# A change to a kernel

A Trainium2 kernel in Tile. Each change is traced through the code before it is run; then its result is given, and at the end why.

## The inputs

From the reference program:

~~~python
D_MODEL = 1024
BATCH = 1
SEQ = 256
DEPTH = 1
CHUNK = 64
Q_BLOCK = 128
EPS = 1e-6
MLA_HEADS = 8
QK_NOPE = 64
QK_ROPE = 32
QK_HEAD = QK_NOPE + QK_ROPE
V_HEAD = 64
Q_LORA = 256
KV_LORA = 128
ROPE_THETA = 10000.0
LRU_WIDTH = 1024
LRU_BLOCKS = 8
LRU_BW = LRU_WIDTH // LRU_BLOCKS
CONV_WIDTH = 4
LRU_C = 8.0
PEER_HEADS = 8
N_KEYS = 128
N_EXPERTS = N_KEYS * N_KEYS
PEER_DKEY = 256
PEER_HALF = PEER_DKEY // 2
PEER_TOPK = 16
TOKEN_BLOCK = 128
IN_COLS = Q_LORA + KV_LORA + QK_ROPE + 2 * LRU_WIDTH + 2 * D_MODEL
IN_SPLITS = [Q_LORA, Q_LORA + KV_LORA, Q_LORA + KV_LORA + QK_ROPE,
             Q_LORA + KV_LORA + QK_ROPE + LRU_WIDTH,
             Q_LORA + KV_LORA + QK_ROPE + 2 * LRU_WIDTH]
N_HEADS_ATTN = 8
HEAD_DIM = 64
ATTN_WIDTH = N_HEADS_ATTN * HEAD_DIM
MOBA_BLOCK = 256
MOBA_TOPK = 3
Q_CHUNK = 32
ROPE_THETA_2 = 500000.0
ROT_DIM = HEAD_DIM // 4
CONV_WIDTH_2 = 512
CONV_K = 3
N_BRANCH = 2
N_GROUPS = 4
EXPERTS_PER_GROUP = 8
TOPK_IN_GROUP = 2
N_MOD = 6
def setup_inputs(seed=0):
    out = dict(first_inputs(seed))
    for name, value in second_inputs(seed + 1).items():
        if name != "x":
            out[name + "_2"] = value
    return out
def setup_inputs(seed=0):
    import zlib
    import numpy as np
    out = dict(_drawn_inputs(seed))
    spreads = {}
    factors = {'norm1_g': 6.223,
     'q_a_norm_g': 8.0,
     'kv_a_norm_g': 8.0,
     'q_norm_g': 8.0,
     'k_norm_g': 8.0,
     'conv_b': 4.096,
     'b_rg': 8.0,
     'b_ig': 7.972,
     'norm2_g': 15.865,
     'g_norm1_2': 5.715,
     'g_norm2_2': 28.944,
     'g_q_2': 64.0,
     'g_k_2': 64.0,
     'conv_b_2': 64.0,
     'b_rg_2': 64.0,
     'b_re_2': 64.0}
    for name, (base, spread) in spreads.items():
        noise = np.random.default_rng([zlib.crc32(name.encode()), seed]).standard_normal(out[name].shape)
        drawn = base * np.exp(spread * noise) if base else spread * noise
        out[name] = __import__('jax').numpy.asarray(drawn.astype(out[name].dtype))
    for name, factor in factors.items():
        out[name] = (out[name] * factor).astype(out[name].dtype)
    return out
~~~

## The kernel

This version passes the check below. Parts that the changes do not touch are left out, as marked.

~~~python
import contextlib
import itertools
import math
import numpy as np
import concourse.bass as bass
from concourse import mybir
F32 = mybir.dt.float32
F32R = mybir.dt.float32r
F16 = mybir.dt.float16
I32 = mybir.dt.int32
U32 = mybir.dt.uint32
AF = mybir.ActivationFunctionType
ALU = mybir.AluOpType
AX = mybir.AxisListType
PSUM = bass.MemoryType.PSUM
P = 128
T = 256
D = 1024
NC = 8
# ... lines 20 to 25 left out
def _cols(v):
    return np.ascontiguousarray(np.asarray(v).reshape(-1, P).T)
def _layout(i):
    f = {k: np.asarray(v) for k, v in i.items()}
    a = {}
# ... lines 31 to 37 stand in the diff
        off += c.shape[1]
        cols.append(c)
    for name in ("conv_w", "conv_w_2"):
        w = f[name][0]
        c = np.concatenate([_cols(w[k]) for k in range(w.shape[0])], axis=1)
        COLS[name] = (off, c.shape[1])
        off += c.shape[1]
# ... lines 45 to 62 stand in the diff
    a["w_in"] = tiled(w_in[:, 416:], 512)
    a["w_up"] = np.concatenate([tiled(f["w_uq"][0], 768)[0], f["w_ukv"][0]], axis=1)
    a["w_gate"] = np.concatenate(
        [f["w_rg"][0].transpose(1, 0, 2).reshape(P, -1), f["w_ig"][0].transpose(1, 0, 2).reshape(P, -1)], axis=1)
    a["w_o_attn"] = tiled(f["w_o_attn"][0], 1024)[0]
    a["w_o_lru"] = tiled(f["w_o_lru"][0], 512)
# ... lines 69 to 78 stand in the diff
    a["w_o"] = tiled(f["w_o_2"][0], 512)
    a["w_r"] = tiled(np.concatenate([f["w_rg_2"][0], np.zeros((D, 4), np.float32), f["w_re_2"][0]], axis=1), 40)[0]
    for n in ("w1", "w3"):
        w = f[n + "_2"][0].reshape(8, 4, 4, 2, P, 512)
        a[n] = w.transpose(0, 2, 4, 3, 1, 5).reshape(32, P, 4 * D)
    w = f["w2_2"][0].reshape(8, 4, 4, P, D)
    a["w2"] = w.transpose(0, 2, 3, 1, 4).reshape(32, P, 4 * D)
    consts, off = [], 0
    def put(name, c):
        nonlocal off
        c = np.broadcast_to(np.asarray(c, np.float32), (P, c.shape[-1]))
        CONSTS[name] = (off, c.shape[1])
# ... lines 91 to 93 left out
    put("ident", np.eye(P))
    put("ones", np.ones((P, P)))
    masks = [np.where((r[None, :] // 64) <= (r[:, None] // 64), 0.0, NEG), np.where(r[None, :] <= r[:, None], 0.0, NEG),
             r[:, None] < r[None, :]]
    masks = [m.astype(np.float32) for m in masks]
    put("eps", np.full((1, 1), EPS))
    put("iota", np.arange(P)[None, :].astype(np.float32))
    inv = np.float32(1.0) / (np.float32(10000.0) ** (np.arange(0, 32, 2, dtype=np.float32) / np.float32(32)))
    put("inv_freq", inv[None, :].astype(np.float32))
    inv2 = np.float32(500000.0) ** (-np.arange(0, 16, 2, dtype=np.float32) / np.float32(16))
    ang = np.arange(T, dtype=np.float32)[:, None] * inv2[None, :].astype(np.float32)
    put("cos2", np.cos(ang).astype(np.float32).reshape(2, P, 8).transpose(1, 0, 2).reshape(P, 16))
# ... lines 106 to 112 stand in the diff
def _rsqrt(nc, k, src, scale, y, v, t):
    nc.scalar.activation(y, src, AF.Abs_reciprocal_sqrt, bias=k.const("eps"), scale=scale)
    nc.vector.tensor_scalar(v, src, scale, EPS, ALU.mult, ALU.add)
    nc.vector.scalar_tensor_tensor(t, y, -0.5, y, ALU.mult, ALU.mult)
    nc.vector.tensor_tensor(t, t, v, ALU.mult)
    nc.vector.scalar_tensor_tensor(y, t, 1.5, y, ALU.add, ALU.mult)
# ... lines 119 to 125 stand in the diff
    def col(name, j=0, n=None):
        o, w = COLS[name]
        return k.cols[:, o + j:o + (w if n is None else j + n)]
    def const(name):
        o, w = CONSTS[name]
# ... lines 131 to 137 stand in the diff
    def slot(n):
        return k.arena[:, n * 4 * D:(n + 1) * 4 * D] if n < 8 else k.more[n - 8]
    ring = itertools.chain((3, 4, 5, 6, 0, 7) * 2, (3, 4), itertools.cycle((8, 5, 6, 2, 0, 7, 3, 4, 1, 9)))
    ahead = {}
    def load2(name, g=None):
        if (name, g) not in ahead:
            src = ap[name] if g is None else ap[name][g]
            ahead[name, g] = slot(next(ring))[:, :src.shape[1]]
            nc.sync.dma_start(ahead[name, g], src)
        return ahead[name, g]
    k.load2 = load2
    k.next2 = lambda: slot(next(ring))
    k.slot = slot
# ... lines 151 to 178 stand in the diff
    _warm(nc, k)
    for c in range(NC):
        if c % 2:
            nc.scalar.activation(sq[:, c, :], k.xT[:, c, :], AF.Square)
        else:
            nc.vector.tensor_tensor(sq[:, c, :], k.xT[:, c, :], k.xT[:, c, :], ALU.mult)
        nc.tensor.matmul(acc[:, :T], k.ones, sq[:, c, :], start=c == 0, stop=c == NC - 1)
    _rsqrt(nc, k, acc[:, :T], 1.0 / D, y, v, t)
    return y
def _modulate(nc, k, gain, mod, s_shift, s_scale, sq, tmp, hi, lo, y=None):
    A = tmp[:, 3 * T:3 * T + NC]
    nc.vector.scalar_tensor_tensor(A, mod[:, 8 * s_scale:8 * s_scale + 8], 1.0, gain, ALU.add, ALU.mult)
    if y is None:
        y = _stats(nc, k, sq, tmp)
    for c in range(NC):
        sh = mod[:, 8 * s_shift + c:8 * s_shift + c + 1]
        nc.vector.scalar_tensor_tensor(sq[:, c, :], k.xT[:, c, :], A[:, c:c + 1], y, ALU.mult, ALU.mult)
        nc.scalar.activation(hi[:, c, :], sq[:, c, :], AF.Identity, bias=sh)
        nc.vector.scalar_tensor_tensor(lo[:, c, :], sq[:, c, :], sh, hi[:, c, :].bitcast(F32), ALU.add, ALU.subtract)
def _warm(nc, k):
    nc.scalar.activation(k.warm, k.xT[:, 0, 0:1], AF.Abs_reciprocal_sqrt, bias=k.const("eps"), scale=0.0)
def _halves(tc, nc, pool, w):
    a, n = w.shape[1:]
    hi, lo = (pool.tile([P, D], F32R, name=t, tag=t)[:, :a * n].rearrange("p (a n) -> p a n", a=a) for t in ("wh", "wl"))
    with tc.high_priority(offset=AHEAD):
        nc.scalar.copy(hi, w)
        nc.vector.tensor_tensor(lo, w, hi.bitcast(F32), ALU.subtract)
    return hi, lo
def _cols3(tc, nc, pool, w, rh, rl, outs):
    wh, wl = _halves(tc, nc, pool, w)
    kc = w.shape[1]
    for j, out in enumerate(outs):
        cs = slice(j * P, (j + 1) * P)
        for c in range(kc):
            nc.tensor.matmul(out, wh[:, c, cs], rh[:, c, :], start=c == 0, stop=False)
            nc.tensor.matmul(out, wh[:, c, cs], rl[:, c, :], start=False, stop=False)
            nc.tensor.matmul(out, wl[:, c, cs], rh[:, c, :], start=False, stop=c == kc - 1)
def _rows3(tc, nc, pool, w, hh, hl, outs):
    for cp in range(4):
        wh, wl = _halves(tc, nc, pool, w[:, 2 * cp:2 * cp + 2, :])
        for tb, out in enumerate(outs):
# ... lines 220 to 250 left out
        per = 512 // nk
        for g in range(8 // per):
            b = k.pa.tile([P, 512], F32, name="pa", tag="pa")
# ... lines 254 to 263 left out
        sm = pool.tile([P, 8], F32, name="att_sm", tag="att_sm")
# ... lines 265 to 272 left out
            o = k.pa.tile([P, 512], F32, name="pa", tag="pa")
            b = k.pa.tile([P, 512], F32, name="pa", tag="pa")
# ... lines 275 to 287 left out
            b = k.pa.tile([P, 512], F32, name="pa", tag="pa")
# ... lines 289 to 292 left out
def _rope_tables(nc, k, pool, pos):
# ... lines 294 to 297 left out
    for tb in range(2):
# ... lines 299 to 306 left out
    c2 = float(np.float32(np.floor((2 * math.pi - c1) * 2.0 ** 21) / 2.0 ** 21))
# ... lines 308 to 315 left out
    nc.scalar.activation(cos, ang, AF.Sin, scale=0.5)
# ... lines 317 to 319 left out
def _softplus_cols(nc, k, pool):
# ... lines 321 to 323 left out
    e, s, s2, a, z = tl("sp_e"), tl("sp_s"), tl("sp_s2"), tl("sp_a"), tl("sp_z")
    nc.scalar.activation(a, lam, AF.Abs)
    nc.scalar.activation(e, a, AF.Exp, scale=-1.0)
# ... lines 327 to 339 left out
def _front1(tc, nc, ap, k):
    ps, pa = k.ps, k.pa
    def bank(pool=None):
        return (pool or ps).tile([P, 512], F32, name="pa" if pool is pa else "ps", tag="pa" if pool is pa else "ps")
    def flat(t):
        return t.rearrange("p a t -> p (a t)")
    with (
        tc.tile_pool(name="f1a", bufs=1) as one,
        tc.tile_pool(name="f1b", bufs=2) as two,
    ):
        ring = itertools.cycle((5, 6, 7))
        def load(name, g=None):
            src = ap[name] if g is None else ap[name][g]
            w = k.slot(next(ring))[:, :src.shape[1]]
            nc.sync.dma_start(w, src)
            return w
        def wpiece(name, g):
            return load(name, g).rearrange("p (c n) -> p c n", c=NC)
        nc.sync.dma_start(k.cols, ap["cols"])
        pos = one.tile([P, 2], I32, name="pos_i")
# ... lines 360 to 371 stand in the diff
        _ada_load(nc, load, csr, b, 0, range(4))
# ... lines 373 to 379 stand in the diff
        wup = k.slot(3)
        nc.sync.dma_start(wup[:, :2560], ap["w_up"])
        wuq = wup[:, :1536].rearrange("p (c n) -> p c n", c=2)
        wukv = wup[:, 1536:2560]
        attnT = wup[:, :4 * T].rearrange("p (c t) -> p c t", c=4)
        vv = [wup[:, 2560 + 512 * t:3072 + 512 * t].rearrange("p (h e) -> p h e", h=8) for t in range(2)]
        wg = k.slot(1)[:, 2048:].rearrange("p (a n o) -> p a n o", a=2, n=8)
        nc.sync.dma_start(wg.rearrange("p a n o -> p (a n o)"), ap["w_gate"])
        masks = one.tile([P, P], F32, name="chunkmask")
        nc.sync.dma_start(masks, ap["masks"][:, :P])
        hh, hl = k.hr[:, :8, :], k.hr[:, 8:, :]
# ... lines 391 to 395 left out
        qT, kT = qk16[:96, :8, :], qk16[:96, 8:, :]
# ... lines 397 to 405 left out
        for tb in range(2):
            tsl = slice(tb * P, (tb + 1) * P)
# ... lines 408 to 411 left out
            nc.vector.scalar_tensor_tensor(jk[:, :256], pr[:, :256], 1.0 / 256, pr[:, :256], ALU.mult, ALU.mult,
                                           accum_out=ss[:, 0:1])
            nc.vector.scalar_tensor_tensor(jk[:, 256:384], pr[:, 256:384], 1.0 / 128, pr[:, 256:384], ALU.mult, ALU.mult,
                                           accum_out=ss[:, 1:2])
# ... lines 416 to 422 left out
                nc.vector.tensor_scalar(cqT[:, j, tsl], b[:, j * P:(j + 1) * P], k.col("q_a_norm_g", j, 1), None, ALU.mult)
            nc.vector.tensor_scalar(ckT[:, tsl], b[:, 256:384], k.col("kv_a_norm_g"), None, ALU.mult)
# ... lines 425 to 431 left out
            for g in range(2):
                b = bank(pa)
                nc.tensor.matmul(b, ckT[:, tsl], wukv[:, g * 512:(g + 1) * 512], start=True, stop=True)
                bv = b.rearrange("p (h e) -> p h e", h=4)
# ... lines 436 to 517 left out
        for g in range(2):
            w = wpiece("w_o_lru", g)
            for q in range(2):
                b = proj(w, q, rh, rl)
                m = 4 * g + 2 * q
                t = two.tile([P, 512], F32, name="yt", tag="proj")
                nc.vector.tensor_tensor(t, flat(gm[:, 8 + m:10 + m, :]), b, ALU.mult)
                nc.vector.tensor_tensor(t, t, flat(gm[:, m:m + 2, :]), ALU.add)
                nc.scalar.copy(flat(yh[:, m:m + 2, :]), t)
                nc.vector.tensor_tensor(flat(yl[:, m:m + 2, :]), t, flat(yh[:, m:m + 2, :]).bitcast(F32), ALU.subtract)
        for g in range(2):
            w = wpiece("w_out", g)
            for q in range(2):
                b = proj(w, q, yh, yl)
                for j in range(2):
# ... lines 533 to 646 stand in the diff
            best = scratch([8, 16])
            pos = scratch([8, 16], U32)
            c2 = [scratch([T]) for _ in range(2)]
            for h in range(8):
                if h % 4 == 0:
                    hs = slice(h, h + 4)
                    yield nc.vector.tensor_tensor(cand[:, hs], m[:, hs, 0, :, None].to_broadcast([P, 4, 16, 16]),
                                                  m[:, hs, 1, None, :].to_broadcast([P, 4, 16, 16]), ALU.add), 1.1
                ch = cand[:, h].rearrange("p a b -> p (a b)")
                yield nc.vector.max(best[:, h, :8], ch), 0.33
                yield nc.vector.max_index(pos[:, h, :8], best[:, h, :8], ch), 0.33
                yield nc.vector.match_replace(c2[h % 2], best[:, h, :8], ch, -3.0e38), 0.33
                yield nc.vector.max(best[:, h, 8:], c2[h % 2]), 0.33
# ... lines 660 to 676 stand in the diff
                yield nc.vector.tensor_copy(pf, pa), 0.15
                for h in (0, 4):
                    hs = slice(h, h + 4)
                    yield nc.vector.tensor_tensor(pick[:, hs], pf[:, hs, :, None].to_broadcast([P, 4, 16, 16]),
# ... lines 681 to 761 stand in the diff
        return (pool or ps).tile([P, 512], F32, name="pa" if pool is pa else "ps", tag="pa" if pool is pa else "ps")
    def flat(t):
        return t.rearrange("p a t -> p (a t)")
    with (
        tc.tile_pool(name="f2a", bufs=1) as one,
        tc.tile_pool(name="f2b", bufs=2) as two,
    ):
        load = k.load2
        def wpiece(name, g):
            return load(name, g).rearrange("p (c n) -> p c n", c=NC)
        room = k.extra.tile([P, 4 * D], F32, name="room", tag="ring")
        causal = room[:, 3584:3712]
        nc.sync.dma_start(causal, ap["masks"][:, P:2 * P])
        hh, hl = k.hr[:, :8, :], k.hr[:, 8:, :]
# ... lines 776 to 778 left out
        qT, kT = big[:64, :8, :], big[:64, 8:, :]
# ... lines 780 to 789 left out
        for tb in range(2):
# ... lines 791 to 808 left out
        for q in range(2):
# ... lines 810 to 815 left out
            bc = proj(wc, q, hh, hl)
# ... lines 817 to 866 left out
    k.before = pool.tile([P, P], F16, name="before")
# ... lines 868 to 872 left out
    b = k.pa.tile([P, 512], F32, name="pa", tag="pa")
# ... lines 874 to 882 left out
        k.xtok = [[k.ps.tile([P, 512], F32, name="ps", tag="ps") for _ in range(2)] for _ in range(2)]
        k.lg = k.pa.tile([P, 512], F32, name="pa", tag="pa")
    for c in (2 * q, 2 * q + 1):
        for tb in range(2):
# ... lines 887 to 889 left out
def _moe(tc, nc, ap, k, out):
    ps = k.ps
    with (
        tc.tile_pool(name="moa", bufs=1) as one,
        tc.tile_pool(name="mod", bufs=1, space=bass.MemoryType.DRAM) as dram,
    ):
        k.more = [(k.extra, one)[n].tile([P, 4 * D], F32, name=f"ring{n}", tag="ring") for n in range(2)]
        iota = k.const("iota")
        def small(shape, name, dt=F32):
# ... lines 899 to 914 left out
        for tb in range(2):
# ... lines 916 to 922 left out
        for tb in range(2):
# ... lines 924 to 932 left out
        for tb in range(2):
# ... lines 934 to 939 left out
        b = k.pa.tile([P, 512], F32, name="pa", tag="pa")
# ... lines 941 to 948 left out
        sl = slq[:, 0]
# ... lines 950 to 961 left out
                pick = one.tile([P, P], F32, name="pick", tag=f"c{tb + 1}")
# ... lines 963 to 965 left out
                b = k.pa.tile([P, 512], F32, name="pa", tag="pa")
# ... lines 967 to 989 left out
            b = k.pa.tile([P, 512], F32, name="pa", tag="pa")
# ... lines 991 to 1007 left out
            b = ps.tile([P, 512], F32, name="ps", tag="ps")
# ... lines 1009 to 1013 left out
        left = dram.tile([8, 4 * T], F32, name="left")
        def load(name, g):
            w = k.load2(name, g)
            return w.rearrange("p (c e n) -> p c e n", c=2, e=4) if name != "w2" else w.rearrange("p (e n) -> p e n", e=4)
        xg = gather(0)
        for q in range(8):
            ab = []
            for name in ("w1", "w3"):
                b = ps.tile([P, 512], F32, name="ps", tag="ps")
# ... lines 1023 to 1038 left out
            b = ps.tile([P, 512], F32, name="ps", tag="ps")
# ... lines 1040 to 1045 left out
            y = [ps.tile([P, 512], F32, name="ps", tag="ps") for _ in range(2)]
# ... lines 1047 to 1056 left out
            else:
                for h in range(2):
                    for f0 in (0, 2):
                        w = k.next2().rearrange("p (f e n) -> p f e n", f=2, e=4)
                        for f in range(2):
                            src = ap["w2"][4 * q + f0 + f].rearrange("p (e n) -> p e n", e=4)[:, :, h * 512:(h + 1) * 512]
# ... lines 1063 to 1067 left out
                b = k.pa.tile([P, 512], F32, name="pa", tag="pa")
# ... lines 1069 to 1079 left out
        with tc.If(n > CAP):
# ... lines 1081 to 1083 left out
                    b = ps.tile([P, 512], F32, name="ps", tag="ps")
# ... lines 1085 to 1090 left out
            with tc.For_i(0, 8, 1) as q:
                wt = k.slot(2)[:, :4 * T].rearrange("p (e t) -> p e t", e=4)
                nc.sync.dma_start(wt.rearrange("p e t -> p (e t)"), left[bass.ds(q, 1), :].to_broadcast([P, 4 * T]))
                for e in range(4):
                    wts = {}
                    for name, s0 in (("w1", 3), ("w3", 4), ("w2", 5)):
                        w = k.slot(s0)
                        for cp in range(4):
                            src = ap[name][bass.ds(4 * q + cp, 1)]
# ... lines 1100 to 1107 left out
                    for f in range(4):
                        b = ps.tile([P, 512], F32, name="ps", tag="ps")
                        for i, name in enumerate(("w1", "w3")):
                            for c in range(NC):
                                nc.tensor.matmul(b[:, i * T:(i + 1) * T], wts[name][:, c, f * P:(f + 1) * P], hT[:, c, :],
                                                 start=c == 0, stop=c == NC - 1)
                        nc.scalar.activation(hd[:, f, :], b[:, :T], AF.Silu)
                        nc.vector.tensor_tensor(hd[:, f, :], hd[:, f, :], b[:, T:], ALU.mult)
                    for c in range(NC):
                        b = ps.tile([P, 512], F32, name="ps", tag="ps")
                        for f in range(4):
                            nc.tensor.matmul(b[:, :T], wts["w2"][:, f, c * P:(c + 1) * P], hd[:, f, :], start=f == 0, stop=f == 3)
                        t = k.slot(7)[:, c * T:(c + 1) * T]
                        nc.vector.tensor_tensor(t, b[:, :T], wt[:, e, :], ALU.mult)
                        nc.vector.scalar_tensor_tensor(k.xT[:, c, :], t, k.mod2[:, 40 + c:41 + c], k.xT[:, c, :],
                                                       ALU.mult, ALU.add)
            nc.sync.dma_start(out, k.xT.rearrange("p c t -> p (c t)"))
# ... lines 1125 to 1142 stand in the diff
def kernel(**inputs):
    import concourse.bacc as bacc
    import concourse.tile as tile
    from concourse.bass_utils import run_bass_kernel_spmd
    arrays = _layout(inputs)
    nc = bacc.Bacc("TRN2", target_bir_lowering=False, num_devices=1)
    ap = {n: nc.dram_tensor(n, a.shape, mybir.dt.from_np(a.dtype), kind="ExternalInput").ap() for n, a in arrays.items()}
    out = nc.dram_tensor("out_0_dram", (P, NC * T), F32, kind="ExternalOutput").ap()
# ... lines 1151 to 1153 left out
    got = r.results[0]["out_0_dram"]
    return np.ascontiguousarray(got.reshape(P, NC, T).transpose(2, 1, 0).reshape(1, T, D))
~~~

## The check

Each version is built for the chip and then run in the instruction-level simulator with its race detector on. The run must end, and the outputs must be finite and agree with the reference within bounds. A version can fail by a data race, a semaphore race, a deadlock, NaN or inf, wrong values, a read of memory that it has not written, or a refusal by the build. The simulator fills memory that was never written with NaN and refuses most reads of bytes that still belong to an earlier tile. Tile gives a tile its slot at its first write; tiles of one tag take their slots in the order in which the code first writes them, while other ready work may be reordered; a deadlock over slots is found when the kernel is built.

## Change 1, to the kernel above

~~~diff
--- before.py
+++ after.py
@@ -31,7 +31,7 @@
     a["xT"] = f["x"][0].T.reshape(NC, P, T).transpose(1, 0, 2)
     a["positions"] = f["positions"].reshape(2, P).T
     cols, off = [], 0
-    for name in ("c", "b_ada", "norm1_g", "norm2_g", "q_a_norm_g", "kv_a_norm_g", "conv_b", "b_rg", "b_ig",
+    for name in ("c", "c_2", "b_ada", "norm1_g", "norm2_g", "q_a_norm_g", "kv_a_norm_g", "conv_b", "b_rg", "b_ig",
                  "lru_lambda", "b_ada_2", "g_norm1_2", "g_norm2_2", "conv_b_2"):
         c = _cols(f[name][0])
         COLS[name] = (off, c.shape[1])
@@ -45,18 +45,18 @@
         cols.append(c)
     a["cols"] = np.concatenate(cols, axis=1)
     rows, off = [], 0
-    for name in ("q_norm_g", "k_norm_g", "c_2", "g_q_2", "g_k_2", "b_rg_2", "b_re_2"):
+    for name in ("q_norm_g", "k_norm_g", "g_q_2", "g_k_2", "b_rg_2", "b_re_2"):
         r = f[name].reshape(-1)
         ROWS[name] = (off, r.size)
         off += r.size
         rows.append(r)
     a["rows"] = np.concatenate(rows)[None, :]
     def ada(w):
-        return w.reshape(D, 48, P).transpose(1, 2, 0)
+        return w.reshape(4, 2, P, 3, 2 * D).transpose(3, 0, 2, 1, 4).reshape(12, P, 4 * D)
     def tiled(w, n):
         k, m = w.shape
         return w.reshape(k // P, P, m // n, n).transpose(2, 1, 0, 3).reshape(m // n, P, (k // P) * n)
-    a["w_ada"] = f["w_ada"][0].reshape(4, 2, P, 3, 2 * D).transpose(3, 0, 2, 1, 4).reshape(12, P, 4 * D)
+    a["w_ada"] = ada(f["w_ada"][0])
     a["w_ada_2"] = ada(f["w_ada_2"][0])
     w_in = f["w_in"][0]
     a["w_mla"] = tiled(w_in[:, :416], 416)[0]
@@ -69,10 +69,8 @@
     a["w_out"] = tiled(f["w_out"][0], 512)
     a["w_query"] = tiled(f["w_query"][0], P).reshape(4, 4, P, D).transpose(0, 2, 1, 3).reshape(4, P, 4 * D)
     a["keysT"] = f["sub_keys"][0].reshape(16, P, P).transpose(2, 0, 1).reshape(P, 16 * P)
-    u = f["expert_u"][0].reshape(P, P, NC, P)
-    a["u"] = u.transpose(1, 3, 2, 0).reshape(P, P, D)
-    v = f["expert_v"][0].reshape(P, P, D)
-    a["v"] = v.transpose(1, 0, 2)
+    a["u"] = f["expert_u"][0]
+    a["v"] = f["expert_v"][0]
     a["w_in_2"] = tiled(f["w_in_2"][0], 512)
     a["w_pa"] = tiled(f["w_pa_2"][0], 1024)[0]
     a["w_pb"] = tiled(f["w_pb_2"][0], 1024)[0]
@@ -106,7 +104,6 @@
     put("sin2", np.sin(ang).astype(np.float32).reshape(2, P, 8).transpose(1, 0, 2).reshape(P, 16))
     a["consts"] = np.concatenate(consts, axis=1)
     a["masks"] = np.concatenate(masks, axis=1)
-    a["iota4"] = np.broadcast_to(np.repeat(r, 4).astype(np.float32)[None, :], (P, 4 * P))
     return {k: np.ascontiguousarray(v) for k, v in a.items()}
 class K:
     pass
@@ -119,7 +116,7 @@
 def _setup(tc, nc, ap, k, pool):
     k.cols = pool.tile([P, ap["cols"].shape[1]], F32, name="cols")
     k.consts = pool.tile([P, ap["consts"].shape[1]], F32, name="consts")
-    k.rows = pool.tile([P, ap["rows"].shape[1] - D - 192], F32, name="rows")
+    k.rows = pool.tile([P, ap["rows"].shape[1] - 192], F32, name="rows")
     k.xT = pool.tile([P, NC, T], F32, name="xT")
     k.mod = pool.tile([P, 48], F32, name="mod")
     k.mod2 = pool.tile([P, 48], F32, name="mod2")
@@ -131,7 +128,7 @@
         return k.consts[:, o:o + w]
     def row(name):
         o, w = ROWS[name]
-        return k.rows[:, o - D - 192:o - D - 192 + w]
+        return k.rows[:, o - 192:o - 192 + w]
     k.arena = pool.tile([P, 8 * 4 * D], F32, name="arena")
     k.hr = pool.tile([P, 16, T], F32R, name="hr", tag="hr")
     k.persist = pool
@@ -151,28 +148,32 @@
     k.col, k.const, k.row = col, const, row
     k.warm = pool.tile([P, 1], F32, name="warm")
     k.ident, k.ones = const("ident"), const("ones")
-def _silu_row(nc, cs, c, row_dram):
-    nc.sync.dma_start(c, row_dram.to_broadcast([P, D]))
-    nc.scalar.activation(cs, c, AF.Tanh, scale=0.5)
-    nc.vector.scalar_tensor_tensor(cs, cs, 1.0, c, ALU.add, ALU.mult)
-    nc.vector.tensor_scalar(cs, cs, 0.5, None, ALU.mult)
-def _ada_load(nc, load, csr, b, n, cps):
+def _silu_cols(nc, k, pool, name, tag):
+    th8 = pool.tile([P, NC], F32, name="th8")
+    cs = pool.tile([P, NC, 32], F32, name=tag)
+    nc.scalar.activation(th8, k.col(name), AF.Tanh, scale=0.5)
+    nc.vector.scalar_tensor_tensor(th8, th8, 1.0, k.col(name), ALU.add, ALU.mult)
+    nc.vector.tensor_scalar(th8, th8, 0.5, None, ALU.mult)
+    nc.vector.tensor_copy(cs, th8[:, :, None].to_broadcast([P, NC, 32]))
+    return cs
+def _ada_load(nc, load, csr, b, n, cps, name="w_ada"):
     for cp in cps:
-        w = load("w_ada", 4 * n + cp).rearrange("p (c m) -> p c m", c=2)
+        w = load(name, 4 * n + cp).rearrange("p (c m) -> p c m", c=2)
         for cc in range(2):
             c = 2 * cp + cc
             for j in range(4):
                 nc.tensor.matmul(b[32 * j:32 * j + 32, :], csr[:, c, :], w[:, cc, 512 * j:512 * j + 512],
                                  start=c == 0, stop=c == NC - 1)
-def _ada_set(nc, k, two, b, n):
+def _ada_set(nc, k, two, b, n, mod=None, bias="b_ada"):
+    mod = k.mod if mod is None else mod
     m = two.tile([P, 512], F32, name="ada_m", tag="proj")
     nc.scalar.copy(m, b)
     bt = k.pa.tile([P, 512], F32, name="pa", tag="pa")
     for q in range(4):
         nc.tensor.transpose(bt[:, q * P:(q + 1) * P], m[:, q * P:(q + 1) * P], k.ident)
-    nc.vector.tensor_tensor(k.mod[:, 16 * n:16 * n + 16].rearrange("p (j q) -> p j q", j=4),
+    nc.vector.tensor_tensor(mod[:, 16 * n:16 * n + 16].rearrange("p (j q) -> p j q", j=4),
                             bt.rearrange("p (q j r) -> p j q r", q=4, j=4)[:, :, :, 0],
-                            k.col("b_ada", 16 * n, 16).rearrange("p (j q) -> p j q", j=4), ALU.add)
+                            k.col(bias, 16 * n, 16).rearrange("p (j q) -> p j q", j=4), ALU.add)
 def _stats(nc, k, sq, tmp):
     v, y, t = tmp[:, :T], tmp[:, T:2 * T], tmp[:, 2 * T:3 * T]
     acc = k.pa.tile([P, 512], F32, name="pa", tag="pa")
@@ -360,12 +361,7 @@
         nc.sync.dma_start(pos, ap["positions"])
         nc.sync.dma_start(k.consts, ap["consts"])
         nc.sync.dma_start(flat(k.xT), ap["xT"].rearrange("p c t -> p (c t)"))
-        csr = one.tile([P, NC, 32], F32, name="csr")
-        th8 = one.tile([P, NC], F32, name="th8")
-        nc.scalar.activation(th8, k.col("c"), AF.Tanh, scale=0.5)
-        nc.vector.scalar_tensor_tensor(th8, th8, 1.0, k.col("c"), ALU.add, ALU.mult)
-        nc.vector.tensor_scalar(th8, th8, 0.5, None, ALU.mult)
-        nc.vector.tensor_copy(csr, th8[:, :, None].to_broadcast([P, NC, 32]))
+        csr = _silu_cols(nc, k, one, "c", "csr")
         sq = k.slot(1)[:, :2048].rearrange("p (j t) -> p j t", t=T)
         y = _stats(nc, k, sq, k.slot(4))
         b = bank(pa)
@@ -373,7 +369,7 @@
         _ada_set(nc, k, two, b, 0)
         gains = one.tile([P, 192], F32, name="gains")
         nc.sync.dma_start(gains, ap["rows"][:, :192].to_broadcast([P, 192]))
-        nc.sync.dma_start(k.rows, ap["rows"][:, D + 192:].to_broadcast([P, k.rows.shape[1]]))
+        nc.sync.dma_start(k.rows, ap["rows"][:, 192:].to_broadcast([P, k.rows.shape[1]]))
         wm = k.slot(0)[:, :NC * 416].rearrange("p (c n) -> p c n", c=NC)
         nc.sync.dma_start(wm.rearrange("p c n -> p (c n)"), ap["w_mla"])
         wg0 = wpiece("w_in", 4)
@@ -533,114 +529,106 @@
                     m = 4 * g + 2 * q + j
                     nc.vector.scalar_tensor_tensor(k.xT[:, m, :], b[:, j * T:(j + 1) * T], k.mod[:, 16 + m:17 + m],
                                                    k.xT[:, m, :], ALU.mult, ALU.add)
-RATE = 2
-RAW = 4
-SHARE = 1.0
-GSCALE = 2.0 ** 15
-def _peer(tc, nc, ap, k):
+def _unit(k, n, count=1):
+    return k.arena[:, n * D:(n + count) * D]
+def _peer_scores(tc, nc, ap, k, stage):
     ps = k.ps
-    with (
-        tc.tile_pool(name="pe1", bufs=1) as one,
-        tc.tile_pool(name="pe2", bufs=2) as two,
-    ):
-        X = k.arena.rearrange("p (j t) -> p j t", t=T)
-        off = [0]
-        def scratch(shape, dt=F32):
-            n = int(np.prod(shape))
-            v = k.arena[:, 64 * T + off[0]:64 * T + off[0] + n]
-            off[0] += n
-            assert off[0] <= 64 * T
-            if dt != F32:
-                v = v.bitcast(dt)
-            if len(shape) == 2:
-                v = v.rearrange("p (a b) -> p a b", b=shape[1])
-            if len(shape) == 3:
-                v = v.rearrange("p (a b c) -> p a b c", b=shape[1], c=shape[2])
-            return v
-        iota4 = one.tile([P, P, 4], F16, name="iota4")
-        tmp = scratch([4 * T])
-        nc.sync.dma_start(tmp[:, :4 * P], ap["iota4"])
-        nc.vector.tensor_copy(iota4.rearrange("p a b -> p (a b)"), tmp[:, :4 * P])
-        hh, hl = k.hr[:, :8, :], k.hr[:, 8:, :]
-        _modulate(nc, k, k.col("norm2_g"), k.mod, 3, 4, scratch([NC, T]), tmp, hi=hh, lo=hl)
-        def lin(raw, out):
-            _cols3(tc, nc, k.wide, raw.rearrange("p (c n) -> p c n", c=NC), hh, hl, [out])
-            fill()
-        todo = []
-        def fill(budget=SHARE):
-            while todo and budget > 0:
-                got = next(todo[0], None)
+    k.pe = stage.enter_context(tc.tile_pool(name="pe1", bufs=1, side="right"))
+    off = [0]
+    def scratch(shape, dt=F32):
+        n = int(np.prod(shape))
+        v = k.arena[:, 64 * T + off[0]:64 * T + off[0] + n]
+        off[0] += n
+        assert off[0] <= 64 * T
+        if dt != F32:
+            v = v.bitcast(dt)
+        if len(shape) == 2:
+            v = v.rearrange("p (a b) -> p a b", b=shape[1])
+        if len(shape) == 3:
+            v = v.rearrange("p (a b c) -> p a b c", b=shape[1], c=shape[2])
+        return v
+    k.scratch, k.off = scratch, off
+    hh, hl = k.hr[:, :8, :], k.hr[:, 8:, :]
+    off[0] = 4 * T
+    _modulate(nc, k, k.col("norm2_g"), k.mod, 3, 4, scratch([NC, T]), k.arena[:, 64 * T:68 * T], hi=hh, lo=hl)
+    def lin(raw, out):
+        _cols3(tc, nc, k.wide, raw.rearrange("p (c n) -> p c n", c=NC), hh, hl, [out])
+        k.fill(1.0)
+    k.todo = todo = [[], []]
+    def fill(budget, blocks=(0, 1)):
+        for tb in blocks:
+            while todo[tb] and budget > 0:
+                got = next(todo[tb][0], None)
                 if got is None:
-                    todo.pop(0)
+                    todo[tb].pop(0)
                 else:
                     tc.keep_in_program_order(got[0])
                     budget -= got[1]
-        def stream(src):
-            raw = two.tile([P, D], F32, name="raw", tag="raw", bufs=RAW)
-            nc.sync.dma_start(raw, src)
-            return raw
-        off[0] = 4 * D
-        qT = scratch([16, T])
-        keys = scratch([16, P])
-        S = [scratch([16, P]) for _ in range(2)]
-        nc.sync.dma_start(keys.rearrange("p a n -> p (a n)"), ap["keysT"])
-        best1 = []
+    k.fill = fill
+    off[0] = 4 * D
+    qT = scratch([16, T])
+    keys = scratch([16, P])
+    k.S = S = [scratch([16, P]) for _ in range(2)]
+    nc.sync.dma_start(keys.rearrange("p a n -> p (a n)"), ap["keysT"])
+    k.best1 = best1 = []
+    for tb in range(2):
+        off[0] = tb * 3 * D
+        best1.append((scratch([8, 2, 16]), scratch([8, 2, 16], U32), [scratch([P]) for _ in range(2)], off[0]))
+    def top16(tb, ns):
+        s, (m, ix, s2, _) = S[tb], best1[tb]
+        for n in ns:
+            mv, iv = m[:, n // 2, n % 2, :], ix[:, n // 2, n % 2, :]
+            yield nc.vector.max(mv[:, :8], s[:, n, :]), 0.2
+            yield nc.vector.max_index(iv[:, :8], mv[:, :8], s[:, n, :]), 0.2
+            yield nc.vector.match_replace(s2[n % 2], mv[:, :8], s[:, n, :], -3.0e38), 0.2
+            yield nc.vector.max(mv[:, 8:], s2[n % 2]), 0.2
+            yield nc.vector.max_index(iv[:, 8:], mv[:, 8:], s2[n % 2]), 0.2
+    for p, sl in enumerate((0, 3, 1, 2)):
+        raw = k.slot(sl)
+        nc.sync.dma_start(raw, ap["w_query"][p])
+        bq = [ps.tile([P, 512], F32, name="ps", tag="ps") for _ in range(2)]
+        for q in range(2):
+            b = bq[q]
+            if p + q == 0:
+                w = [_halves(tc, nc, k.wide, raw[:, u * D:(u + 1) * D].rearrange("p (c n) -> p c n", c=NC)) for u in range(3)]
+                for c in range(NC):
+                    for u, (wh, wl) in enumerate(w):
+                        o = bq[u // 2][:, u % 2 * T:(u % 2 + 1) * T]
+                        nc.tensor.matmul(o, wh[:, c], hh[:, c, :], start=c == 0 and u != 1, stop=False)
+                        nc.tensor.matmul(o, wh[:, c], hl[:, c, :], start=False, stop=False)
+                        nc.tensor.matmul(o, wl[:, c], hh[:, c, :], start=False, stop=c == NC - 1 and u != 0)
+            for j in range(2):
+                u = 2 * q + j
+                if p or u == 3:
+                    lin(raw[:, u * D:(u + 1) * D], b[:, j * T:(j + 1) * T])
+            nc.scalar.copy(qT[:, 4 * p + 2 * q:4 * p + 2 * q + 2, :].rearrange("p a t -> p (a t)"), b)
         for tb in range(2):
-            off[0] = tb * 3 * D
-            best1.append((scratch([8, 2, 16]), scratch([8, 2, 16], U32), [scratch([P]) for _ in range(2)], off[0]))
-        def top16(tb, ns):
-            s, (m, ix, s2, _) = S[tb], best1[tb]
-            for n in ns:
-                mv, iv = m[:, n // 2, n % 2, :], ix[:, n // 2, n % 2, :]
-                yield nc.vector.max(mv[:, :8], s[:, n, :]), 0.2
-                yield nc.vector.max_index(iv[:, :8], mv[:, :8], s[:, n, :]), 0.2
-                yield nc.vector.match_replace(s2[n % 2], mv[:, :8], s[:, n, :], -3.0e38), 0.2
-                yield nc.vector.max(mv[:, 8:], s2[n % 2]), 0.2
-                yield nc.vector.max_index(iv[:, 8:], mv[:, 8:], s2[n % 2]), 0.2
-        for p, sl in enumerate((0, 3, 1, 2)):
-            raw = k.slot(sl)
-            nc.sync.dma_start(raw, ap["w_query"][p])
-            bq = [ps.tile([P, 512], F32, name="ps", tag="ps") for _ in range(2)]
-            for q in range(2):
-                b = bq[q]
-                if p + q == 0:
-                    w = [_halves(tc, nc, k.wide, raw[:, u * D:(u + 1) * D].rearrange("p (c n) -> p c n", c=NC)) for u in range(3)]
-                    for c in range(NC):
-                        for u, (wh, wl) in enumerate(w):
-                            o = bq[u // 2][:, u % 2 * T:(u % 2 + 1) * T]
-                            nc.tensor.matmul(o, wh[:, c], hh[:, c, :], start=c == 0 and u != 1, stop=False)
-                            nc.tensor.matmul(o, wh[:, c], hl[:, c, :], start=False, stop=False)
-                            nc.tensor.matmul(o, wl[:, c], hh[:, c, :], start=False, stop=c == NC - 1 and u != 0)
-                for j in range(2):
-                    u = 2 * q + j
-                    if p or u == 3:
-                        lin(raw[:, u * D:(u + 1) * D], b[:, j * T:(j + 1) * T])
-                nc.scalar.copy(qT[:, 4 * p + 2 * q:4 * p + 2 * q + 2, :].rearrange("p a t -> p (a t)"), b)
-            for tb in range(2):
-                b = ps.tile([P, 512], F32, name="ps", tag="ps")
-                for j in range(4):
-                    n = 4 * p + j
-                    nc.tensor.matmul(b[:, j * P:(j + 1) * P], qT[:, n, tb * P:(tb + 1) * P], keys[:, n, :],
-                                     start=True, stop=True)
-                nc.scalar.copy(S[tb][:, 4 * p:4 * p + 4, :].rearrange("p a n -> p (a n)"), b)
-                todo.append(top16(tb, range(4 * p, 4 * p + 4)))
-        done = [0]
-        def upair(p):
             b = ps.tile([P, 512], F32, name="ps", tag="ps")
-            for j in range(2):
-                lin(stream(ap["u"][2 * p + j]), b[:, j * T:(j + 1) * T])
-            bv = b.rearrange("p (j t) -> p j t", j=2)
-            t = done[0]
-            xs = X[:, 2 * p:2 * p + 2, :]
-            if t < T:
-                nc.scalar.activation(xs[:, :, t:], bv[:, :, t:], AF.Gelu_apprx_tanh)
-            if t:
-                nc.scalar.activation(bv[:, :, :t], bv[:, :, :t], AF.Gelu_apprx_tanh)
-                nc.vector.tensor_tensor(xs[:, :, :t], xs[:, :, :t], bv[:, :, :t], ALU.mult)
-        ij = one.tile([P, 2, T], F16, name="ij")
-        g2 = one.tile([P, 2, T], F16, name="g2")
+            for j in range(4):
+                n = 4 * p + j
+                nc.tensor.matmul(b[:, j * P:(j + 1) * P], qT[:, n, tb * P:(tb + 1) * P], keys[:, n, :],
+                                 start=True, stop=True)
+            nc.scalar.copy(S[tb][:, 4 * p:4 * p + 4, :].rearrange("p a n -> p (a n)"), b)
+            todo[tb].append(top16(tb, range(4 * p, 4 * p + 4)))
+GU, GV = 6, 8
+def _peer_experts(tc, nc, ap, k):
+    with (
+        tc.tile_pool(name="pe2", bufs=2) as two,
+        tc.tile_pool(name="psum_b", bufs=2, space=PSUM) as pb,
+        tc.tile_pool(name="psum_y", bufs=1, space=PSUM) as py,
+        tc.tile_pool(name="psum_a", bufs=2, space=PSUM) as k.pa,
+    ):
+        one, scratch, off, todo, S, best1 = k.pe, k.scratch, k.off, k.todo, k.S, k.best1
+        hr = k.hr
+        identr = one.tile([P, P], F32R, name="identr")
+        nc.vector.tensor_copy(identr, k.ident)
         iota16 = one.tile([P, 16], F16, name="iota16")
         nc.vector.tensor_copy(iota16, k.const("iota")[:, :16])
+        idx = one.tile([P, T], U32, name="idx")
+        gT = one.tile([P, T], F32, name="gT")
+        wz = [one.tile([P, 4, 64], F32, name=f"wz{n}") for n in range(4)]
+        for w in wz:
+            nc.vector.memset(w, 0.0)
         def route(tb):
             s, (m, ix, _, off[0]) = S[tb], best1[tb]
             cand = s.rearrange("p a n -> p (a n)").rearrange("p (h a b) -> p h a b", a=16, b=16)
@@ -660,17 +648,13 @@
                 yield nc.vector.max_index(pos[:, h, 8:], best[:, h, 8:], c2[h % 2]), 0.33
             e = scratch([8, 16])
             sm = scratch([8])
-            yield nc.vector.tensor_tensor(e, best, best[:, :, 0:1].to_broadcast([P, 8, 16]), ALU.subtract), 0.15
-            nc.scalar.activation(e, e, AF.Exp)
-            yield nc.vector.tensor_reduce(sm, e, AX.X, ALU.add), 0.15
-            yield nc.vector.reciprocal(sm, sm), 0.15
-            yield nc.vector.tensor_scalar(sm, sm, GSCALE, None, ALU.mult), 0.15
-            yield nc.vector.tensor_tensor(e, e, sm[:, :, None].to_broadcast([P, 8, 16]), ALU.mult), 0.15
             ixf = scratch([128], F16).rearrange("p (h a n) -> p h a n", h=8, a=2)
             yield nc.vector.tensor_copy(ixf, ix), 0.15
-            pa, pf, sel = scratch([8, 16], U32), scratch([64], F16).rearrange("p (h n) -> p h n", h=8), scratch([8, 16])
+            pa, pf = scratch([8, 16], U32), scratch([64], F16).rearrange("p (h n) -> p h n", h=8)
+            sel = [scratch([8, 16]) for _ in range(2)]
             pick = s.rearrange("p a n -> p (a n)")[:, :D].bitcast(F16).rearrange("p (h a b) -> p h a b", h=8, a=16)
             assert off[0] <= (tb + 1) * 3 * D
+            tsl = slice(tb * P, (tb + 1) * P)
             b = k.pa.tile([P, 512], F32, name="pa", tag="pa")
             for half, op, arg in ((0, ALU.logical_shift_right, 4), (1, ALU.bitwise_and, 15)):
                 yield nc.vector.tensor_scalar(pa, pos, arg, None, op), 0.15
@@ -681,81 +665,92 @@
                                                   iota16[:, None, None, :].to_broadcast([P, 4, 16, 16]), ALU.is_equal), 0.6
                     yield nc.vector.tensor_tensor(pick[:, hs], pick[:, hs],
                                                   ixf[:, hs, half, None, :].to_broadcast([P, 4, 16, 16]), ALU.mult), 0.6
-                    yield nc.vector.tensor_reduce(sel[:, hs], pick[:, hs], AX.X, ALU.add), 1.1
-                nc.tensor.transpose(b[:, half * P:(half + 1) * P], sel.rearrange("p h n -> p (h n)"), k.ident)
-            nc.tensor.transpose(b[:, 256:384], e.rearrange("p h n -> p (h n)"), k.ident)
-            tsl = slice(tb * P, (tb + 1) * P)
-            yield nc.vector.tensor_copy(ij[:, :, tsl], b[:, :2 * P].rearrange("p (a t) -> p a t", a=2)), 0.15
-            yield nc.vector.tensor_copy(g2[:, 0, tsl], b[:, 256:384]), 0.15
-            yield nc.vector.tensor_tensor(g2[:, 1, tsl], b[:, 256:384], g2[:, 0, tsl], ALU.subtract), 0.15
-        todo.extend(route(tb) for tb in range(2))
-        p0 = 0
-        while todo:
-            upair(p0)
-            p0 += 1
-        def tokens(t0, J):
+                    yield nc.vector.tensor_reduce(sel[half][:, hs], pick[:, hs], AX.X, ALU.add), 1.1
+            yield nc.vector.scalar_tensor_tensor(sel[0], sel[0], 128.0, sel[1], ALU.mult, ALU.add), 0.15
+            nc.tensor.transpose(b[:, :P], sel[0].rearrange("p h n -> p (h n)"), k.ident)
+            yield nc.vector.tensor_copy(idx[:, tsl], b[:, :P]), 0.15
+            yield nc.vector.tensor_tensor(e, best, best[:, :, 0:1].to_broadcast([P, 8, 16]), ALU.subtract), 0.15
+            nc.scalar.activation(e, e, AF.Exp)
+            yield nc.vector.tensor_reduce(sm, e, AX.X, ALU.add), 0.15
+            yield nc.vector.reciprocal(sm, sm), 0.15
+            yield nc.vector.tensor_tensor(e, e, sm[:, :, None].to_broadcast([P, 8, 16]), ALU.mult), 0.15
+            nc.tensor.transpose(b[:, P:2 * P], e.rearrange("p h n -> p (h n)"), k.ident)
+            yield nc.vector.tensor_copy(gT[:, tsl], b[:, P:2 * P]), 0.15
+        for tb in range(2):
+            todo[tb].append(route(tb))
+        ht = one.tile([P, 2, 2, D], F32R, name="ht")
+        def by_tokens(tb):
+            for a in range(2):
+                for g in range(2):
+                    b = k.pa.tile([P, 512], F32, name="pa", tag="pa")
+                    for j in range(4):
+                        src = hr[:, 8 * a + 4 * g + j, tb * P:(tb + 1) * P].bitcast(F32)
+                        nc.tensor.transpose(b[:, j * P:(j + 1) * P], src, k.ident)
+                    nc.scalar.copy(ht[:, tb, a, 512 * g:512 * g + 512], b)
+        csr = _silu_cols(nc, k, one, "c_2", "csr2")
+        ring = itertools.cycle((3, None))
+        def load(name, g):
+            n = next(ring)
+            w = k.slot(n) if n is not None else two.tile([P, 4 * D], F32, name="adaw", tag="adaw", bufs=1)
+            nc.sync.dma_start(w, ap[name][g])
+            return w
+        def modulation2(n):
             b = k.pa.tile([P, 512], F32, name="pa", tag="pa")
-            bv = b.rearrange("p (t j) -> p t j", t=4)
-            hot = two.tile([P, 4, P, 4], F16, name="hot", tag="e")
-            A, B, Bh, Bl = (hot[:, n] for n in range(4))
-            for o, x, y, op in ((hot[:, :2], iota4, ij, ALU.is_equal), (hot[:, 2:], B, g2, ALU.mult)):
-                nc.vector.tensor_tensor(o, x[:, None].to_broadcast([P, 2, P, 4]),
-                                        y[:, :, None, t0:t0 + 4].to_broadcast([P, 2, P, 4]), op)
-            for tt in range(4):
-                nc.tensor.matmul(bv[:, tt, :], A[:, :, tt], Bh[:, :, tt], start=True, stop=False)
-                nc.tensor.matmul(bv[:, tt, :], A[:, :, tt], Bl[:, :, tt], start=False, stop=True)
-            xv = X[:, :, t0:t0 + 4].rearrange("p j t -> p t j")
-            nc.vector.tensor_tensor(xv[:, :, :J], xv[:, :, :J], bv[:, :, :J], ALU.mult)
-            if J < P:
-                nc.scalar.copy(xv[:, :, J:], bv[:, :, J:])
-        for p in range(p0, 64):
-            while done[0] < min(T, 4 * int((p + 1 - p0) * RATE)):
-                tokens(done[0], 2 * p)
-                done[0] += 4
-            upair(p)
-        while done[0] < T:
-            tokens(done[0], P)
-            done[0] += 4
-        c2 = k.slot(0)[:, :D]
-        acc = [ps.tile([P, 512], F32, name="ps", tag="ps") for q in range(4)]
-        parts = []
-        def vunit(u, c):
-            o = acc[c // 2][:, (c % 2) * T:(c % 2 + 1) * T]
-            cs = slice(c * P, (c + 1) * P)
-            vh, vl, eh, el = parts[u]
-            nc.tensor.matmul(o, vh[:, cs], eh, start=u == 0 and c % 2 == 0, stop=False)
-            nc.tensor.matmul(o, vh[:, cs], el, start=False, stop=False)
-            nc.tensor.matmul(o, vl[:, cs], eh, start=False, stop=u == P - 1 and c % 2 == 1)
-        for p in range(64):
-            e = two.tile([P, 2, 2, T], F32R, name="e", tag="e")
-            eh, el = e[:, 0], e[:, 1]
-            nc.scalar.copy(eh, X[:, 2 * p:2 * p + 2, :])
-            nc.vector.tensor_tensor(el, X[:, 2 * p:2 * p + 2, :], eh.bitcast(F32), ALU.subtract)
-            for j in range(2):
-                vh, vl = _halves(tc, nc, k.wide, stream(ap["v"][2 * p + j])[:, None, :])
-                parts.append((vh[:, 0], vl[:, 0], eh[:, j, :], el[:, j, :]))
-                if 2 * p + j < P - 3:
-                    for c in range(NC):
-                        vunit(2 * p + j, c)
-            n = p - 10
-            if n == -1:
-                _silu_row(nc, c2, k.slot(0)[:, D:2 * D], ap["rows"][:, 192:D + 192])
-            if 0 <= n < 48:
-                w = k.slot(0)[:, (1 + n % 3) * D:(2 + n % 3) * D]
-                nc.sync.dma_start(w, ap["w_ada_2"][n])
-                nc.vector.scalar_tensor_tensor(w, w, 1.0, c2, ALU.mult, ALU.mult, accum_out=k.mod2[:, n:n + 1])
-            if p >= 56 and p % 2 == 0:
-                k.load2("w_in_2", (p - 56) // 2)
-        nc.vector.tensor_tensor(k.mod2, k.mod2, k.col("b_ada_2", 0, 48), ALU.add)
-        gate = one.tile([P, NC], F32, name="gate")
-        nc.vector.tensor_scalar(gate, k.mod[:, 40:48], 1.0 / GSCALE, None, ALU.mult)
-        for c in range(0, NC, 2):
-            for u in range(P - 3, P):
-                vunit(u, c)
-                vunit(u, c + 1)
-            for m in (c, c + 1):
-                nc.vector.scalar_tensor_tensor(k.xT[:, m, :], acc[m // 2][:, (m % 2) * T:(m % 2 + 1) * T],
-                                               gate[:, m:m + 1], k.xT[:, m, :], ALU.mult, ALU.add)
+            _ada_load(nc, load, csr, b, n, range(4), "w_ada_2")
+            _ada_set(nc, k, two, b, n, k.mod2, "b_ada_2")
+        by_tokens(0)
+        by_tokens(1)
+        modulation2(0)
+        k.fill(1e9, (0,))
+        nv = itertools.cycle(range(GV))
+        def rows(t, name, out):
+            nc.gpsimd.indirect_dma_start(out=out, out_offset=None, in_=ap[name],
+                                         in_offset=bass.IndirectOffsetOnAxis(ap=idx[:, t:t + 1], axis=0))
+        for tb in range(2):
+            acc = py.tile([P, D], F32, name="acc", tag="acc")
+            for r in range(32):
+                s4 = two.tile([P, 4], F32, name="s4", tag="s4", bufs=4)
+                vs = []
+                for j in range(4):
+                    t = tb * P + 32 * j + r
+                    u = two.tile([P, D], F32, name="ug", tag="ug", bufs=GU)
+                    rows(t, "u", u)
+                    v = _unit(k, next(nv))
+                    rows(t, "v", v)
+                    vs.append(v)
+                    b = pb.tile([P, D], F32, name="bc", tag="bc")
+                    pick = identr[:, 32 * j + r:32 * j + r + 1].to_broadcast([P, P])
+                    for h in range(2):
+                        for a in range(2):
+                            nc.tensor.matmul(b[:, 512 * h:512 * h + 512], pick, ht[:, tb, a, 512 * h:512 * h + 512],
+                                             start=a == 0, stop=a == 1)
+                    nc.vector.scalar_tensor_tensor(u, u, 1.0, b, ALU.mult, ALU.mult, accum_out=s4[:, j:j + 1])
+                nc.scalar.activation(s4, s4, AF.Gelu_apprx_tanh)
+                w = wz[r % 4]
+                nc.vector.tensor_tensor(w[:, :, 31], s4, gT[:, tb * P:(tb + 1) * P].rearrange("p (j r) -> p r j", j=4)[:, r],
+                                        ALU.mult)
+                for h in range(2):
+                    for j in range(4):
+                        nc.tensor.matmul(acc[32 * j:32 * j + 32, 512 * h:512 * h + 512], w[:, j, 31 - r:63 - r],
+                                         vs[j][:, 512 * h:512 * h + 512], start=r == 0, stop=r == 31)
+                if tb == 0:
+                    if r < 16:
+                        k.fill(4.0, (1,))
+                    if r in (4, 8):
+                        modulation2(r // 4)
+            if tb == 0:
+                k.fill(1e9, (1,))
+            y = two.tile([P, D], F32, name="yp", tag="yp", bufs=1)
+            nc.scalar.copy(y, acc)
+            for g in range(2):
+                b = k.pa.tile([P, 512], F32, name="pa", tag="pa")
+                for j in range(4):
+                    c = 4 * g + j
+                    nc.tensor.transpose(b[:, j * P:(j + 1) * P], y[:, c * P:(c + 1) * P], k.ident)
+                for j in range(4):
+                    c = 4 * g + j
+                    x = k.xT[:, c, tb * P:(tb + 1) * P]
+                    nc.vector.scalar_tensor_tensor(x, b[:, j * P:(j + 1) * P], k.mod[:, 40 + c:41 + c], x, ALU.mult, ALU.add)
 def _front2(tc, nc, ap, k):
     ps, pa = k.ps, k.pa
     def bank(pool=None):
@@ -1125,18 +1120,24 @@
 def _program(tc, ap, out):
     nc = tc.nc
     k = K()
-    with (
-        tc.tile_pool(name="persist", bufs=1) as pool,
-        tc.tile_pool(name="psum", bufs=5, space=PSUM) as k.ps,
-        tc.tile_pool(name="psum_a", bufs=3, space=PSUM) as k.pa,
-    ):
+    with tc.tile_pool(name="persist", bufs=1) as pool, contextlib.ExitStack() as extra:
+        @contextlib.contextmanager
+        def banks():
+            with (
+                tc.tile_pool(name="psum", bufs=5, space=PSUM) as k.ps,
+                tc.tile_pool(name="psum_a", bufs=3, space=PSUM) as k.pa,
+            ):
+                yield
         _setup(tc, nc, ap, k, pool)
         with tc.tile_pool(name="router", bufs=1) as router:
             _router_setup(k, router)
-            with contextlib.ExitStack() as extra:
+            with contextlib.ExitStack() as stage:
+                with banks(), tc.tile_pool(name="wide", bufs=3) as k.wide:
+                    _front1(tc, nc, ap, k)
+                    _peer_scores(tc, nc, ap, k, stage)
+                _peer_experts(tc, nc, ap, k)
+            with banks():
                 with tc.tile_pool(name="wide", bufs=3) as k.wide:
-                    _front1(tc, nc, ap, k)
-                    _peer(tc, nc, ap, k)
                     k.extra = extra.enter_context(tc.tile_pool(name="extra", bufs=1, side="right"))
                     _front2(tc, nc, ap, k)
                 _moe(tc, nc, ap, k, out)
~~~

### Trace

1. The hunks in order.
 - `_layout`: `c_2` moves from `rows` to `cols`; `u` and `v` become plain row tables [16384, 1024]; `w_ada_2` is packed like `w_ada`; `iota4` goes.
 - `_setup`: the offset of `k.rows` falls from D+192 to 192.
 - `_silu_cols`, `_ada_load` and `_ada_set` take a name, a destination and a bias.
 - `_front1`: uses `_silu_cols`; the `rows` DMA starts at 192.
 - `_peer` is split into `_peer_scores` (pool `pe1` on the right side, kept open by `stage`) and `_peer_experts` (pools `pe2`, `psum_b`, `psum_y`, `psum_a`; indirect gathers; arena units 0..7).
 - `route`: gives `idx` and `gT` instead of `ij` and `g2`.
 - `_program`: a `banks()` context is opened twice, and `wide` is closed before the experts.

2. Rows and columns. `ROWS` without `c_2` puts `g_q_2` right after the two q/k norm gains. Those two are 96 each, hence 192. `ap["rows"][:, 192:]` has the width of `k.rows`, and `row()` subtracts 192. `k.col("c_2")` reads eight columns, which the DMA into `k.cols` wrote in `_front1`. The layout agrees.

3. PSUM in the experts stage. `psum_b`: [128,1024] fp32 is 4096 bytes, two banks, times 2 bufs = 4. `psum_y`: 2. `psum_a`: 2. The total is 8, with the `banks()` pools closed by then. It fits exactly.

4. Accumulation in `acc`. Does one group's `start` clear another's bits? The output is `acc[32*j:32*j+32, 512*h:512*h+512]`, so each (j, h) owns one quadrant of one bank. The Trainium skill's PSUM page says that on trn2 the clear covers the bank times the written quadrants. At r=0 all eight groups start on disjoint regions; at r=17 they add; at r=31 they stop. The weight slice `w[:, j, 31-r:63-r]` is 31:63 at r=0, 14:46 at r=17 and 0:32 at r=31. Column 31 falls on output row r each time, and the memset supplies zeros elsewhere. The token is 32j+r, as in `t`. The arithmetic is right.

5. The broadcast of h. `pick` is column 32j+r of `identr`, repeated 128 times, so every output partition gets row 32j+r of `ht`. The two values of `a` add the high and low parts. `start=a == 0` acts within one bank per h. `ht` is written for both blocks by `by_tokens` before the loop. The VectorE reader has one PSUM input, `b`, and one SBUF input, `u`, which is legal.

6. Indices. `sel[0]*128+sel[1]` is at most 127*128+127 = 16383, exact in fp32 and within the tables. Transposed, `idx[p, t]` holds slot p's expert for token t, and `ap["u"]` row i*128+j matches. `k.fill(1e9, (0,))` exhausts `todo[0]`, including both `idx` and `gT`, before the first `rows`. Block 1 is exhausted before tb becomes 1.

7. Arena. V units 0..7 cover elements 0..8191, slots 0 and 1. The modulation ring takes slot 3, elements 12288..16383. Scratch starts at 16384. For tb=1 the route starts at 3072+768=3840 and adds best 128, pos 128, c2 512, e 128, sm 8, ixf 128, pa 128, pf 64, sel 256, reaching 5320; the assertion allows 6144. It overlaps `qT`, which starts at 4096, but the score matmuls come earlier in the code and the arena is one tracked tile. No fault appears.

8. Slots in `psum_a`. Can `route(1)` holding its `b` strand `modulation2`? At r=4 the modulation bank takes the second slot. `nc.scalar.copy(m, b)` reads it for the last time before `bt` is first written, so `bt` can take that slot. The route bank needs nothing newer. No cycle forms.

9. SBUF space. `wide` (3 bufs of two 4096-byte tags, 24576) closes, but what comes in its place? Persistent tiles per partition:
 - arena 8*4*1024*4 = 131072
 - `hr` 16*256*4 = 16384
 - `xT` 8*256*4 = 8192

 These three make 155648, all in `persist`, which stays open. `mod` and `mod2` add 384.

10. The right-side pool `k.pe` holds `identr` 512, `idx` 1024, `gT` 1024, four `wz` of 4*64*4 = 1024 each, so 4096, `ht` 2*2*1024*4 = 16384, and `csr2` 8*32*4 = 1024. That is 24064, with `iota16` and `th8` 64 more: 24128.

11. `pe2` holds `ug` 6*4096 = 24576, `adaw` with one buf 16384, `yp` 4096, `ada_m` 2*2048 = 4096, and `s4` 4*16 = 64 at least: 49216.

12. Sum: 155648 + 384 + 24128 + 49216 = 229376 bytes. The Trainium skill's SBUF page gives 224 KiB active, which is 229376, and about 208 KiB (212992) usable after the descriptor scratch. The sum reaches the whole physical partition before the small persistent tiles are counted. `consts` holds at least ident 128, ones 128 and iota 128, so 1536 bytes more; `cols` and `rows` add further bytes. The demand is at least 230912, about 17 KiB beyond the usable space and beyond the raw memory as well.

13. Is this count sound against the version before? There, 155648 + 384, consts, cols and rows near 3300, `wide` 24576, `pe1` with iota4, ij and g2 at 1024 each plus `gate` 32, and `pe2` with `raw` 16384 and tag `e` 8192 give about 211600. That lies just under 212992, so the same way of counting agrees with a kernel that fits.

14. Could lifetimes save it? `ht`, `ug`, `wz`, `idx` and `gT` are all live in the r loop. `adaw` is used at r=4 and r=8 inside it. `yp` and `ada_m` are separate tags of `pe2`. `pe1` and `pe2` are open together over `persist`, and no tag is shared among the large tiles. For the space, placing `pe1` on the right side changes only the end it grows from. Nothing printed releases `arena` or `hr` first.

15. Weighing: indices, banks, accumulation groups and routing order hold in the printed lines. The experts stage asks for more SBUF than a partition has, on every schedule and before any run. The forecast is that pool allocation fails in the build.

Verdict before the run: the build refuses it (chance of passing: 5 in 100).

### Result

The version was refused by the build.

~~~text
ValueError: Not enough space for pool "pe2" with 48.125 kb per partition, max_allocated=0 in MemoryType.SB. There was 27.90625 kb per partition left
  Pool allocated at kernel.py:616
  line 1153, in kernel: _program(tc, ap, out)
  line 1123, in _program: with tc.tile_pool(name="persist", bufs=1) as pool, contextlib.ExitStack() as extra:
~~~

## Trying a fix

Step 11 lists the tiles of "pe2" and step 12 finds the shortage. The message's 48.125 kb is `ug` 24, `adaw` 16, `yp` 4, `ada_m` 4 and `s4` 0.125 with each buffer padded to 32 bytes, against 27.90625 kb left.

~~~diff
--- before.py
+++ after.py
@@ -611,5 +611,5 @@
             nc.scalar.copy(S[tb][:, 4 * p:4 * p + 4, :].rearrange("p a n -> p (a n)"), b)
             todo[tb].append(top16(tb, range(4 * p, 4 * p + 4)))
-GU, GV = 6, 8
+GU, GV = (8, 9, 10, 11, 30, 31), 8
 def _peer_experts(tc, nc, ap, k):
     with (
@@ -703,5 +703,5 @@
         modulation2(0)
         k.fill(1e9, (0,))
-        nv = itertools.cycle(range(GV))
+        nu, nv = itertools.cycle(GU), itertools.cycle(range(GV))
         def rows(t, name, out):
             nc.gpsimd.indirect_dma_start(out=out, out_offset=None, in_=ap[name],
@@ -714,5 +714,5 @@
                 for j in range(4):
                     t = tb * P + 32 * j + r
-                    u = two.tile([P, D], F32, name="ug", tag="ug", bufs=GU)
+                    u = _unit(k, next(nu))
                     rows(t, "u", u)
                     v = _unit(k, next(nv))
~~~

Six arena units replace `ug`, so "pe2" needs 24.125 kb of 27.90625. Units 8 to 11 are slot 2, free once `w_query` is consumed; units 30 and 31 lie past `S`, which ends at element 30720. `V`, slot 3 and both routes stay apart. PSUM still totals eight banks. The remaining risk is a second fault in the gathers, the F32R broadcast or the later pools. Chance of passing: 77 in 100.

The patched version passed the check.

The run confirms that six arena units can stand in for the `ug` tile: `pe2` fits, and the gathers, the F32R broadcast and the later pools pass the check too. The patched version was not run on a chip. It cures the fault for the check and gives up no part of the change: there are still six `u` buffers. No other printed place needs mending.

## Why change 1 failed

The Trainium skill's SBUF page sets one limit per partition, and pools that are open together must share it. Here `pe2` opens over `persist`, `router` and the `pe1` pool that `stage` holds. Closing `wide` returns only its own bytes. Before the change the smaller tiles of `_peer` left room beside `wide`. The arena is paid for inside `persist`, so buffers placed in its idle units add nothing.

On a chip. The build refuses this version, so no program exists and nothing reaches a chip.

The trace in hindsight. The forecast was right, by the true cause; steps 9 to 12 decided it, and the 49216 for `pe2` falls short only by the padding of `s4`, which step 11 gave as a minimum.

Step 8 is false: "At r=4 the modulation bank takes the second slot". At least 13 of the 16 units of `top16` work for block 1 remain before `route(1)`, and the route needs 25.5 more before its first transpose writes `b`. Five fills of 4.0 give about 20 by r=4, so `b` has no slot yet. Its conclusion, that no cycle forms, agrees with the passing run.

Step 13 leaned on column and row widths partly left out. The refusal settled the space question only. The patched version then passed with the indices, accumulation groups and slot order unchanged, so the check found no second fault there.

To carry over. When a change swaps one stage's pools for others, multiply each tag's bytes by its `bufs`, add every pool still open on either side, and compare the sum with usable SBUF rather than with what the closed pools gave back.
